# A change to a kernel

A Trainium2 kernel in raw Bass. Each change is traced through the code before it is run; then its result is given, and at the end why.

## The inputs

From the reference program:

~~~python
D_MODEL = 1024
BATCH = 1
SEQ = 512
DEPTH = 1
DEC_BATCH = 8
DEC_SEQ = 1
PAST_LEN = 4096
PAGE_SIZE = 128
MIX_WIDTH = D_MODEL
LRU_WIDTH = MIX_WIDTH // 2
LRU_HEADS = 8
LRU_HEAD_DIM = LRU_WIDTH // LRU_HEADS
CONV_WIDTH = 4
LRU_C = 8.0
MLA_WIDTH = MIX_WIDTH - LRU_WIDTH
MLA_HEADS = 8
QK_NOPE_DIM = 64
QK_ROPE_DIM = 32
QK_HEAD_DIM = QK_NOPE_DIM + QK_ROPE_DIM
V_HEAD_DIM = MLA_WIDTH // MLA_HEADS
Q_LORA_RANK = 256
KV_LORA_RANK = 128
ROPE_THETA = 10000.0
ATTN_SCALE = QK_HEAD_DIM ** -0.5
D_FF = 2816
FFN_CONV_WIDTH = 3
Q_BLOCK = 128
EPS = 1e-6
IN_COLS = 2 * LRU_WIDTH + Q_LORA_RANK + KV_LORA_RANK + QK_ROPE_DIM
IN_SPLITS = (LRU_WIDTH, 2 * LRU_WIDTH, 2 * LRU_WIDTH + Q_LORA_RANK,
             2 * LRU_WIDTH + Q_LORA_RANK + KV_LORA_RANK)
kernel_name = 'hymba_rglru_mla_convffn_adaln_step'
~~~

The reference program's inputs, by name, type and shape:

~~~text
x_prompt: float32 [1, 512, 1024]
x_sample: float32 [8, 1, 1024]
cache_kv_latent: float32 [1, 320, 128, 128]
cache_k_rope: float32 [1, 320, 128, 32]
state_lru_h: float32 [1, 8, 512]
state_lru_conv: float32 [1, 8, 3, 512]
state_ffn_conv: float32 [1, 8, 2, 5632]
page_table: int32 [8, 32]
c_prompt: float32 [1, 1024]
c_sample: float32 [8, 1024]
w_ada: float32 [1, 1024, 6144]
b_ada: float32 [1, 6144]
norm1_g: float32 [1, 1024]
w_in: float32 [1, 1024, 1440]
lru_conv_w: float32 [1, 4, 512]
lru_conv_b: float32 [1, 512]
lru_w_a: float32 [1, 8, 64, 64]
lru_b_a: float32 [1, 512]
lru_w_x: float32 [1, 8, 64, 64]
lru_b_x: float32 [1, 512]
lru_lambda: float32 [1, 512]
q_lora_norm_g: float32 [1, 256]
w_uq: float32 [1, 256, 768]
q_nope_norm_g: float32 [1, 64]
q_rope_norm_g: float32 [1, 32]
kv_lora_norm_g: float32 [1, 128]
k_rope_norm_g: float32 [1, 32]
w_ukv: float32 [1, 128, 1024]
k_nope_norm_g: float32 [1, 64]
lru_out_norm_g: float32 [1, 512]
mla_out_norm_g: float32 [1, 512]
w_o: float32 [1, 1024, 1024]
norm2_g: float32 [1, 1024]
w_up: float32 [1, 1024, 5632]
ffn_conv_w: float32 [1, 3, 5632]
ffn_conv_b: float32 [1, 5632]
w_down: float32 [1, 2816, 1024]
~~~

## The kernel

This version passes the check below. Parts that the changes do not touch are left out, as marked.

~~~python
import math
from contextlib import ExitStack
import concourse.bass as bass
from concourse import mybir
F32 = mybir.dt.float32
FR = mybir.dt.float32r
I32 = mybir.dt.int32
ALU = mybir.AluOpType
ACT = mybir.ActivationFunctionType
AX = mybir.AxisListType
RMAX = bass.bass_isa.ReduceOp.max
P = 128
D = 1024
KT = D // P
NP, NS = 512, 8
T = NP + NS
H = T // 2
LT = 4
LW = LT * P
HEADS = 8
NOPE, ROPE, VD = 64, 32, 64
# ... lines 22 to 100 left out
        self.eng, self.sem, self.n, self.base = eng, sem, 0, 0
# ... lines 102 to 107 left out
    def seq(self, ins):
        self.need(self.did(ins))
# ... lines 110 to 186 left out
J_VP, J_NMLA = job(3), job(7)
# ... lines 188 to 197 left out
def build(nc, t):
    with ExitStack() as ctx:
        def sb(name, shape, dt=F32):
            return ctx.enter_context(nc.sbuf_tensor(name, shape, dt))
# ... lines 202 to 204 left out
        def sem(name):
            return ctx.enter_context(nc.semaphore(name))
# ... lines 207 to 212 left out
        hT = sb("hT", [P, KT, T])
        sq_at = -(-nc.sbuf_base // 32) * 32
        sq = sb("sq", [P, KT, T])
        rs = sb("rs", [P, T])
# ... lines 217 to 229 left out
        RB = sb("RB", [P, RB_SIZE])
# ... lines 231 to 234 left out
        ident, ones = C("ident"), C("ones")
        def pr(name, k=0, n=1, rows=(0, P)):
            return par[rows[0]:rows[1], ROWS[name] + k:ROWS[name] + k + n]
# ... lines 238 to 270 left out
        OL = sb("OL", [P, NS, HEADS])
# ... lines 272 to 282 left out
        wv = RB[:, 3636:3636 + HEADS * VD].rearrange("p (h d) -> p h d", h=HEADS)
# ... lines 284 to 295 left out
        vtok = XX[:, :, 0:HEADS * VD]
        sq_all = sq[:, :, :].rearrange("p k n -> p (k n)")
# ... lines 298 to 302 left out
        lru_sq = hT[:, LT:KT, :]
# ... lines 304 to 316 left out
        assert 2 * LT * P + 3 * T >= LT * T and 5 * 160 + 2 * LW + 720 >= LT * T
        mxH, mxL = parts_at("mixed", [P, LT, T], rb_at)
        mixed_high = [recH[:, k, :] for k in range(LT)] + [mxH[:, k, :] for k in range(LT)]
        mixed_low = [recL[:, k, :] for k in range(LT)] + [mxL[:, k, :] for k in range(LT)]
        hpt_last = sq[:, 0:4, 0:NP]
# ... lines 322 to 352 left out
        ft_tok = sq[0:4 * FT, :, :].rearrange("p k n -> p (k n)")[:, 1536:1536 + 5 * P]
        assert 2 * FT * P <= KT * T + 1536
        ps = [ctx.enter_context(nc.psum_tensor(f"ps{i}", [P, 2, 512], F32)) for i in range(4)]
        psum_full = [sem(f"psum_full{i}") for i in range(4)]
        psum_free = [sem(f"psum_free{i}") for i in range(4)]
        def halves(j, rows=(0, P)):
            return ps[j % 4][rows[0]:rows[1], :, 0:H]
        def flat(j):
            return ps[j % 4][:, :, :].rearrange("p a b -> p (a b)")
# ... lines 362 to 365 left out
        s_par = sem("params_in")
        s_x = [sem(f"x_in{h}") for h in range(2)]
        s_c = sem("conditions_in")
        s_nsum = sem("squares_added")
        s_ada = [sem(f"w_ada_in{i}") for i in range(4)]
        s_ada2 = [sem(f"w_ada_second_in{i}") for i in range(4)]
# ... lines 372 to 378 stand in the diff
        s_bdz = sem("gate_weights_cleared")
        s_out = sem("outputs_stored")
        s_kept = sem("last_rows_stored")
        s_silu = sem("silu_c_done")
        s_sq = sem("squares_done")
        s_rs = sem("rstd_done")
# ... lines 385 to 391 left out
        s_lru = sem("lru_act_done")
        s_lrud = sem("lru_dve_done")
        s_lrn = sem("recurrence_squares_added")
        s_sp = sem("softplus_done")
        s_g = sem("gelu_done")
        s_kr = sem("k_rope_done")
# ... lines 398 to 414 stand in the diff
        s_row = sem("cache_rows_known")
        s_ada_used = sem("w_ada_chunks_used")
        s_lat = [[sem(f"cached_latents{n}_in{e}") for e in range(2)] for n in range(2)]
        s_krc = [sem(f"cached_keys_in{e}") for e in range(2)]
        s_new = sem("new_tokens_key_steps")
        s_tT = sem("latents_transposed_copied")
        s_lo = sem("latents_low_done")
        s_kw = sem("key_weights_split")
        s_kwq = sem("queries_split")
        s_sqd = sem("key_squares_done")
        s_sqr = sem("key_squares_summed")
# ... lines 426 to 432 stand in the diff
        s_tailz = sem("prob_tails_cleared")
        s_krk = sem("rope_key_rows_set")
        s_msk = sem("scores_masked")
        s_sm = sem("decode_score_steps")
# ... lines 437 to 445 stand in the diff
        s_mhi = sem("mixed_high")
        s_mlo = sem("mixed_low")
        s_wohi = sem("output_weights_high")
        s_wolo = sem("output_weights_low")
        s_wfhi = sem("first_output_weights_high")
# ... lines 451 to 454 left out
        s_ol = sem("samples_latent_mix_done")
# ... lines 456 to 482 left out
        def full(eng, j, lap=0):
            eng.wait_ge(psum_full[j % 4], j // 4 + 1 + lap)
        def claim(eng, j, lap=0):
            if j // 4 >= 1 or not isinstance(lap, int):
                eng.wait_ge(psum_free[j % 4], j // 4 + lap)
        def free_value(j, lap=0):
            return j // 4 + 1 + lap
        def kslot(j):
            return ps[j % 3]
# ... lines 492 to 497 left out
        def bank(name):
            return ps[3][:, BANK[name], :]
# ... lines 500 to 516 left out
        def _(sp):
# ... lines 518 to 559 left out
            def query_weights():
                sp.wait_ge(s_xcd, 1)
                sp.dma_start(WQ, t["w_uq"].rearrange("l (k p) n -> p (l k) n", p=P)).then_inc(s_wq, 16)
                sp.dma_start(wv, t["w_ukv"][0].rearrange("p (h n) -> p h n", h=HEADS)[:, :, NOPE:]).then_inc(s_wq, 16)
# ... lines 564 to 575 left out
            for a in range(5):
                sp.wait_ge(psum_free[(J_LOUT[a]) % 4], free_value(J_LOUT[a]))
# ... lines 578 to 581 left out
            for a in range(5, 7):
                sp.wait_ge(psum_free[(J_LOUT[a]) % 4], free_value(J_LOUT[a]))
# ... lines 584 to 611 left out
            def last_rows():
                sp.wait_ge(psum_free[J_FT % 4], free_value(J_FT))
# ... lines 614 to 625 left out
            for n in range(4):
                sp.wait_ge(psum_free[J_Y[n] % 4], free_value(J_Y[n]))
                sp.dma_start(t["o_y_p"][0, P * n:P * n + P, 0:D - P], y_tok[n][:, 0:D - P]).then_inc(s_out, 16)
            sp.wait_ge(psum_free[J_YL % 4], free_value(J_YL))
            sp.dma_start(t["o_y_p"].rearrange("b (n p) d -> p (b n) d", p=P)[:, :, D - P:D], y_last).then_inc(s_out, 16)
            sp.wait_ge(psum_free[J_YS % 4], free_value(J_YS))
# ... lines 632 to 635 left out
        def _(pool):
            nc.gpsimd.memset(BD[:, :, :, :], 0.0).then_inc(s_bdz, 1)
            def add_squares(first, n, squares, added):
                for k in range(1, n):
                    pool.wait_ge(s_sq, squares + k + 1)
                    if k > 1:
                        pool.wait_ge(s_nsum, added + k - 1)
                    nc.gpsimd.tensor_tensor(sq[:, first, :], sq[:, first, :], sq[:, first + k, :], ALU.add).then_inc(s_nsum, 1)
# ... lines 644 to 666 left out
            for k in range(1, LT):
                pool.wait_ge(s_sq, KT + 4 + k + 1)
                if k > 1:
                    pool.wait_ge(s_lrn, k - 1)
                nc.gpsimd.tensor_tensor(lru_sq[:, 0, :], lru_sq[:, 0, :], lru_sq[:, k, :], ALU.add).then_inc(s_lrn, 1)
# ... lines 672 to 677 left out
            def recurrent_low(k):
# ... lines 679 to 681 left out
                nc.gpsimd.tensor_tensor(mixed_low[k], hT[:, k, :], mixed_high[k].bitcast(F32), ALU.subtract).then_inc(s_rlo, 1)
# ... lines 683 to 686 left out
            pool.wait_ge(s_mix, LT)
            for g in range(2):
                low_latents(0, g)
            for u in range(NS):
                for g in range(NG):
# ... lines 692 to 697 left out
                        low_latents(u + 1, g + 2 - NG)
                    if u == NS - 1 and 2 <= g < 2 + LT:
                        recurrent_low(g - 2)
                    if u == NS - 1 and g >= NG - 2:
                        first_low(g + 2 - NG)
# ... lines 703 to 708 stand in the diff
                    for g in range(2):
                        pool.wait_ge(psum_free[(up_job(2 * e + g)) % 4], free_value(up_job(2 * e + g), i))
                        nc.gpsimd.tensor_copy(UT[:, :, bass.ds(FT * g + 2 * i + e, 1)], UU[e][:, g, NP:UW].unsqueeze(2)).then_inc(s_ut, 1)
        @block.tensor
        def _(pe):
            mm = nc.tensor.matmul
            def tr(out, in_, n):
                return nc.tensor.transpose(out, in_, ident[0:n, 0:n])
            def both(j, lhsT, src, start, stop, rows=(0, P), lap=0):
                for h in range(2):
                    last = mm(ps[j % 4][rows[0]:rows[1], h, 0:H], lhsT, src[:, h * H:(h + 1) * H], start=start, stop=stop)
                return last
            def keep_busy(scratch, n):
                for _ in range(n):
                    mm(scratch, ones, cst[:, 0:2 * P], start=True, stop=True)
            spare = ps[3][:, 1, 0:2 * P]
# ... lines 725 to 728 left out
            last.then_inc(psum_full[J_C % 4], 1)
            def turn_x(k):
                j = J_XT[k]
                claim(pe, j)
# ... lines 733 to 736 left out
                tr(flat(j)[:, NP:T], xs_tok[:, P * k:P * k + P], NS).then_inc(psum_full[j % 4], 1)
            def mod_chunk(n, q, arrived):
                j = J_ROW[n]
                if q == 0:
                    claim(pe, j)
                pe.wait_ge(*arrived)
                for kk in range(2):
                    k = 2 * q + kk
                    for g in range(4):
                        last = mm(flat(j)[32 * g:32 * g + 32, 0:256], cT[:, k, :], ring[:, q if n < 2 else q % 2, kk, 256 * g:256 * g + 256],
                                  start=(k == 0), stop=(k == KT - 1))
                last.then_inc(s_ada_used if q < 3 else psum_full[j % 4], 1)
            def later_chunk(c):
                mod_chunk(2 + c // 4, c % 4, (s_ada2[c % 2], 16 * (c // 2 + 1)))
            def mod_columns(n):
                j = J_COL[n]
                claim(pe, j)
                pe.wait_ge(psum_free[J_ROW[n] % 4], free_value(J_ROW[n]))
                for m in range(2):
                    last = tr(flat(j)[:, P * m:P * m + P], rows_of(n)[:, P * m:P * m + P], P)
                last.then_inc(psum_full[j % 4], 1)
            def norm_sum(j, n, base, first=0):
                claim(pe, j)
                for k in range(n):
                    pe.wait_ge(s_sq, base + k + 1)
                    last = both(j, ones, sq[:, first + k, :], k == 0, k == n - 1)
                last.then_inc(psum_full[j % 4], 1)
            def added_sum(j, tile, nth):
                claim(pe, j)
                pe.wait_ge(s_nsum, nth)
                both(j, ones, sq[:, tile, :], True, True).then_inc(psum_full[j % 4], 1)
            def first_chunk(n, q):
                mod_chunk(n, q, (s_ada[q], 16 * (n + 1)))
            pe.wait_ge(psum_free[J_C % 4], free_value(J_C))
# ... lines 771 to 777 left out
            claim(pe, J_PAR)
            pe.wait_ge(s_par, 16 * 3)
            tr(flat(J_PAR)[:, 0:NROWS], par_rows[0:NROWS, 0, :], NROWS).then_inc(psum_full[J_PAR % 4], 1)
            claim(pe, J_FPAR)
            tr(flat(J_FPAR)[:, 0:88], par_rows[0:88, 1, :], 88)
            tr(flat(J_FPAR)[:, 88:176], par_rows[0:88, 2, :], 88).then_inc(psum_full[J_FPAR % 4], 1)
            claim(pe, J_STATE)
# ... lines 785 to 788 left out
            last.then_inc(psum_full[J_STATE % 4], 1)
# ... lines 790 to 792 left out
            both(J_N1, ones, sq[:, 0, :], True, True).then_inc(psum_full[J_N1 % 4], 1)
# ... lines 794 to 805 left out
            def w_in(n):
# ... lines 807 to 816 left out
                last.then_inc(psum_full[j % 4], 1)
# ... lines 818 to 825 left out
            for g in range(2):
                for k in range(LT):
# ... lines 828 to 830 left out
                    both(j, BD[:, g, k, :], XC[:, k, :], True, True).then_inc(psum_full[j % 4], 1)
# ... lines 832 to 834 left out
            mm(flat(J_GR)[:, 0:ROPE], ones[NOPE:QK, :], gdiag, start=True, stop=True).then_inc(psum_full[J_GR % 4], 1)
# ... lines 836 to 839 left out
            last.then_inc(psum_full[J_WT % 4], 1)
# ... lines 841 to 854 left out
            pe.wait_ge(s_sq, KT + 4)
            both(j, C("blk", QK, R)[:, NOPE:QK], sq[NOPE:QK, 3, :], True, True, R).then_inc(psum_full[j % 4], 1)
# ... lines 857 to 859 left out
            def queries(a):
# ... lines 861 to 866 left out
                last.then_inc(psum_full[j % 4], 1)
            def keys_and_values(a):
# ... lines 869 to 871 left out
                mm(flat(j)[:, 512:1024], kvT[:, P * a:P * a + P], wv, start=True, stop=True).then_inc(psum_full[j % 4], 1)
# ... lines 873 to 879 left out
            last.then_inc(psum_full[J_QS % 4], 1)
# ... lines 881 to 883 left out
            both(j, C("perm", QK, R)[:, NOPE:QK], krT[NOPE:QK, :], True, True, R).then_inc(psum_full[j % 4], 1)
# ... lines 885 to 925 left out
            mm(flat(J_SPREAD)[:, 0:NS * HEADS], C("spread", P, R), QRS[NOPE:QK, :, :], start=True, stop=True).then_inc(psum_full[J_SPREAD % 4], 1)
# ... lines 927 to 933 left out
            both(J_NLRU, ones, lru_sq[:, 0, :], True, True).then_inc(psum_full[J_NLRU % 4], 1)
# ... lines 935 to 999 left out
            def new_token_keys():
                bclaim("nk", 0)
                mm(bank("nk")[0:NS, :], kvT[:, NP:T], wkn[:, :], start=True, stop=True).then_inc(is_full("nk"), 1)
# ... lines 1003 to 1006 left out
            def spread_max(u):
                bclaim("mb", u)
                pe.wait_ge(s_am, u)
                mm(bank("mb")[:, 0:HEADS], ones[0:HEADS, :], dmax, start=True, stop=True).then_inc(is_full("mb"), 1)
            def pv(u):
                e = (u - 1) % 2
                bclaim("pv", u)
                pe.wait_ge(s_pd, u)
# ... lines 1015 to 1032 left out
            def unit(u):
                e = u % 2
                pe.wait_ge(s_kwq, 2 * (u + 1))
                for g in range(NG):
# ... lines 1037 to 1043 left out
                    for n in range(GT[g]):
                        j = key_job(u, "k", 4 * g + n)
                        kclaim(j)
                        if n == 0:
                            mm(kslot(j)[:, 0, KWW:KWW + 4 * HEADS], turned[:, r, 4 * P:5 * P], QBD[:, u, :, :], start=True, stop=True)
                        products = ((latH, kwH), (latH, kwL), (latL, kwH))
                        for i, (a, b) in enumerate(products):
                            for h in range(2):
                                last = mm(kslot(j)[:, h, 0:KWW], a[:, r, P * n:P * n + P], b[:, e, h, :],
# ... lines 1053 to 1085 left out
            def out_products(m, k):
                j = J_WO[m]
                for n, (w, src) in enumerate(((wo_high[m], mixed_high), (wo_high[m], mixed_low), (wo_low[m], mixed_high))):
                    last = both(j, w[:, k, :], src[k], k == 0 and n == 0, k == KT - 1 and n == 2)
                if k == KT - 1:
                    last.then_inc(psum_full[j % 4], 1)
# ... lines 1092 to 1096 left out
            def recurrent_part(m, ks):
                if ks[0] == 0:
                    if m < 3:
                        pe.wait_ge(key_free[m], (KEY_JOBS - m + 2) // 3)
                    claim(pe, J_WO[m])
# ... lines 1102 to 1112 left out
            recurrent_part(2, (0,))
            bfree(pe, "mb", NS)
            bfree(pe, "pv", NS)
            j = J_VP
            claim(pe, j)
            for n in range(NS):
# ... lines 1119 to 1133 stand in the diff
                out_products(3, k)
            for m in range(4, KT):
                claim(pe, J_WO[m])
                out_weights(m)
                for k in range(KT):
                    out_products(m, k)
            claim(pe, J_N2)
            pe.wait_ge(s_nsum, KT - 2)
            both(J_N2, ones, sq[:, 0, :], True, False)
            pe.wait_ge(s_sq, 2 * KT + 12)
            both(J_N2, ones, sq[:, KT - 1, :], False, True).then_inc(psum_full[J_N2 % 4], 1)
            j = J_FST
            claim(pe, j)
# ... lines 1147 to 1151 left out
            last.then_inc(psum_full[j % 4], 1)
            def up_products(e, g, k):
                last = three(up_job(2 * e + g), wuH, wuL, KT * g + k, hH, hL, k, k == 0, k == KT - 1)
                if k == KT - 1:
                    last.then_inc(psum_full[up_job(2 * e + g) % 4], 1)
            def up_start(e, g, i):
                claim(pe, up_job(2 * e + g), i)
# ... lines 1159 to 1179 left out
            def first_columns(first):
                pe.wait_ge(s_x2, KT - 1)
                for n in range(first, first + 2):
                    j = J_Y[n]
                    claim(pe, j)
                    for k in range(KT - 1):
                        last = tr(flat(j)[:, P * k:P * k + P], xT[:, k, P * n:P * n + P], P)
                    last.then_inc(psum_full[j % 4], 1)
            for m in range(KT):
                j = J_DOWN[m]
                claim(pe, j)
# ... lines 1191 to 1199 left out
                last.then_inc(psum_full[j % 4], 1)
                if m == 1:
                    pe.wait_ge(s_ut, 2 * FT)
                    claim(pe, J_FT)
                    for q in range(5):
                        last = tr(flat(J_FT)[0:4 * FT, P * q:P * q + P], UT[:, 2 * q:2 * q + 2, :].rearrange("p i m -> p (i m)"), P)
                    last.then_inc(psum_full[J_FT % 4], 1)
            claim(pe, J_YS)
# ... lines 1208 to 1213 left out
            last.then_inc(psum_full[J_YL % 4], 1)
            tr(flat(J_YS)[0:NS, D - P:D], xT[:, KT - 1, NP:T], P).then_inc(psum_full[J_YS % 4], 1)
        @block.scalar
        def _(act):
            A = nc.scalar.activation
            st = Steps(act, s_act)
            epsc = small[:, 0:1]
            def rstd(j, width, rows=(0, P), lap=0, dst=None):
                full(act, j, lap)
                dst = rs[rows[0]:rows[1], :] if dst is None else dst
                A(two(dst), halves(j, rows), ACT.Ln, bias=epsc[rows[0]:rows[1], :], scale=1.0 / width).then_inc(psum_free[j % 4], 1)
                act.wait_ge(psum_free[j % 4], free_value(j, lap))
                return A(dst, dst, ACT.Exp, scale=-0.5)
# ... lines 1227 to 1231 left out
            A(gmod[:, :, :].rearrange("p k n -> p (k n)"), flat(J_C)[:, 0:72], ACT.Tanh, scale=0.5).then_inc(s_silu, 1)
            nc.scalar.preload_act_table_set("natural_log_exp_and_others")
            for k in range(KT):
                j = J_XT[k]
                act.wait_ge(psum_free[j % 4], free_value(j))
                A(sq[:, k, :], xT[:, k, :], ACT.Square).then_inc(s_sq, 1)
            def in_high(n):
# ... lines 1239 to 1241 left out
                A(wiH[:, n % 2, :, :], RA[:, n % 3, :, :], ACT.Copy).then_inc(s_wihi, 1)
            rstd(J_N1, D).then_inc(s_rs, 1)
            in_high(0)
            act.wait_ge(s_shift, 1)
            for k in range(KT):
                act.wait_ge(s_hp, k + 1)
                A(hH[:, k, 0:NP], h1[:, k, 0:NP], ACT.Identity, bias=modT[:, k, 0:1]).then_inc(s_h, 1)
# ... lines 1249 to 1251 left out
            A(small[:, 8:12], small[:, 4:8], ACT.Exp, scale=-1.0).then_inc(s_sp, 1)
            for n in range(2, 6):
                in_high(n)
            def latent(m, dst):
# ... lines 1256 to 1258 left out
                A(two(dst), halves(j, rows), ACT.Copy).then_inc(psum_free[j % 4], 1)
                act.wait_ge(psum_free[j % 4], free_value(j))
                A(sq[rows[0]:rows[1], m - 8, :], dst, ACT.Square).then_inc(s_sq, 1)
# ... lines 1262 to 1265 left out
            for g, dst in ((0, TA), (1, TI)):
                for k in range(LT):
                    j = J_GATE[g * LT + k]
                    full(act, j)
                    A(two(dst[:, k, :]), halves(j), ACT.Tanh, bias=small[:, 20 + 4 * g + k:21 + 4 * g + k],
                      scale=0.5).then_inc(psum_free[j % 4], 1)
            for k in range(LT):
                act.wait_ge(psum_free[(J_GATE[k]) % 4], free_value(J_GATE[k]))
            full(act, J_WT)
            A(keyT[0:NOPE, :], flat(J_WT)[0:NOPE, :], ACT.Copy).then_inc(psum_free[J_WT % 4], 1)
# ... lines 1276 to 1279 left out
            for k in range(LT):
                A(TA[:, k, :], TA[:, k, :], ACT.Tanh, bias=small[:, 28 + k:29 + k], scale=small[:, 28 + k:29 + k]).then_inc(s_ta, 1)
# ... lines 1282 to 1284 left out
            rstd(J_NQ, QL, dst=sq[:, 0, :]).then_inc(s_rs, 1)
            latent(11, krT[NOPE:QK, :])
            in_high(9)
            rstd(J_NKV, KV, dst=sq[:, 1, :]).then_inc(s_rs, 1)
# ... lines 1289 to 1292 left out
            def gate_branch(k):
                j = J_WIN[LT + k]
                full(act, j)
                A(two(GG[:, k, :]), halves(j), ACT.Copy).then_inc(psum_free[j % 4], 1)
            gate_branch(0)
            in_high(10)
            rstd(J_KR[0], 1, (NOPE, QK), dst=sq[NOPE:QK, 2, :]).then_inc(s_rs, 1)
            act.wait_ge(s_tiny, 2)
            A(TA[:, :, :], TA[:, :, :], ACT.Exp, scale=0.5).then_inc(s_lru, 1)
            gate_branch(1)
            in_high(11)
            def prep_squares(j, dst, w):
                full(act, j)
                A(dst[:, 0:w], flat(j)[:, 0:w], ACT.Square).then_inc(s_psq, 1)
            def prep_rstd(i, w):
# ... lines 1308 to 1310 left out
                A(r, r, ACT.Exp, scale=-0.5).then_inc(s_prs, 1)
# ... lines 1312 to 1322 left out
            def key_squares(a):
                prep_squares(J_KV[a], key_sq[a % 2], 512)
                A(vtok[:, a, :], flat(J_KV[a])[:, 512:1024], ACT.Copy).then_inc(s_vtok, 1)
            def lru_squares(first):
                for k in range(first, first + 2):
                    A(lru_sq[:, k, :], GG[:, k, :], ACT.Square).then_inc(s_sq, 1)
            gate_branch(3)
            for k in range(LT):
                act.wait_ge(psum_free[J_WIN[LT + k] % 4], free_value(J_WIN[LT + k]))
            A(GG[:, :, :], GG[:, :, :], ACT.Gelu_apprx_tanh).then_inc(s_g, 1)
            nc.scalar.preload_act_table_set("natural_log_exp_and_others")
            def stored_rows(a):
# ... lines 1335 to 1339 left out
                A(otok[0:n, a, :], flat(j)[0:n, 0:KV + ROPE], ACT.Copy).then_inc(psum_free[j % 4], 1)
            def stored_columns(n, w):
                j = J_LOUT[5 + n]
                full(act, j)
                A(lout[0:w, n, :], flat(j)[0:w, 0:LW], ACT.Copy).then_inc(psum_free[j % 4], 1)
# ... lines 1345 to 1358 left out
            rstd(J_NLRU, LW).then_inc(s_rs, 1)
# ... lines 1360 to 1362 left out
            def rstd_keys(u):
                e = (u - 1) % 2
                act.wait_ge(s_sqr, KTILES * u)
                A(ssd[e], ssd[e], ACT.Ln, bias=epsc, scale=1.0 / NOPE).then_inc(s_act2, 1)
                act.wait_ge(s_act2, u)
                A(ssd[e], ssd[e], ACT.Exp, scale=-0.5).then_inc(s_drs, 1)
            def probs(u):
                e = (u - 1) % 2
                bfree(act, "mb", u)
                A(snd[e], snd[e], ACT.Exp, scale=SCALE).then_inc(s_dp, 1)
            def latents(u, g):
# ... lines 1374 to 1376 left out
                A(turned[:, r, :], kflat(j)[:, 0:5 * P], ACT.Copy).then_inc(s_tT, 1)
                A(latH[:, r, :], kflat(j)[:, 0:4 * P], ACT.Copy).then_inc(key_free[j % 3], 1)
            def head_in(u, name, dst, rows):
                bfull(act, name, u)
                if name == "qt":
                    ins = A(dst[0:rows, :], bank(name)[0:rows, :], ACT.Identity, bias=small[0:rows, 1:2], scale=qscale[0:rows, :])
                else:
                    ins = A(dst[0:rows, :], bank(name)[0:rows, :], ACT.Copy)
                ins.then_inc(is_free(name), 1)
            def head_probs(u, name, blocks):
                at = 0
                act.wait_ge(s_nm, 4 * u + PPOS[blocks[-1]] + 1)
                for n in blocks:
                    w = P * (n + 1)
                    ins = A(hp[:, POFF[n]:POFF[n] + w], bank(name)[:, at:at + w], ACT.Exp, bias=nm[:, n:n + 1], scale=SCALE, accum_out=l_[:, n:n + 1])
                    at += w
                ins.then_inc(is_free(name), 1)
            def mixed(u):
                r = VD * (u % 2)
                bfull(act, "mix", u)
                out = hT[r:r + VD, LT + u // 2, 0:NP].rearrange("p (n q) -> p n q", n=4)
                halves_of = bank("mix")[:, 0:2 * P].rearrange("p (n q) -> p n q", n=2)
                A(out[:, 0:4:3, :], halves_of[0:VD], ACT.Copy)
                A(out[:, 1:3, :], halves_of[VD:2 * VD], ACT.Copy).then_inc(is_free("mix"), 1)
            def unit(u):
                for g in range(NG):
# ... lines 1403 to 1406 left out
                    for n in range(GT[g]):
# ... lines 1408 to 1412 left out
                        A(sqd[(KTILES * u + c) % 3].rearrange("p (h n) -> p h n", h=2), kslot(j)[:, :, 0:4 * NOPE], ACT.Square).then_inc(s_sqd, 1)
                        if n == 0:
                            w = HEADS * GT[g]
                            A(srd[u % 2][:, HEADS * c:HEADS * c + w], kflat(j)[:, KWW:KWW + w], ACT.Copy)
                        A(snd[u % 2][:, HEADS * c:HEADS * c + HEADS].rearrange("p (g h) -> p g h", g=2),
                          kslot(j)[:, :, 4 * NOPE:KWW], ACT.Copy).then_inc(key_free[j % 3], 1)
# ... lines 1419 to 1428 left out
                        if (g, n) == (5, 0) and u == 0:
                            bfull(act, "nk", 0)
                            A(new_sq, bank("nk")[0:NS, :], ACT.Square).then_inc(is_free("nk"), 1)
                        if (g, n) == (6, 2) and u == 0:
                            act.wait_ge(s_new, 1)
                            A(new_rstd, new_rstd, ACT.Ln, bias=epsc[0:NS, :], scale=1.0 / NOPE).then_inc(s_new, 1)
                            act.wait_ge(s_new, 2)
                            A(new_rstd, new_rstd, ACT.Exp, scale=-0.5).then_inc(s_new, 1)
# ... lines 1437 to 1446 left out
            def recurrent_high(k):
                act.wait_ge(s_mix, LT)
                A(mixed_high[k], hT[:, k, :], ACT.Copy).then_inc(s_rhi, 1)
            def first_high(m):
                bfull(act, "pv", NS - 1)
                act.wait_ge(s_wo[m], 16)
                A(wo_high[m], woR[m], ACT.Copy).then_inc(s_wfhi, 1)
            full(act, J_LOUT[6])
            act.wait_ge(s_krk, 1)
            for g in range(2):
                latents(0, g)
# ... lines 1458 to 1463 stand in the diff
                if m >= 4:
                    full(act, J_WO[m - 2])
# ... lines 1466 to 1479 stand in the diff
                    full(act, before, lap)
                A(wuH[:, KT * g:KT * g + KT, :], wup[:, c, KT * g:KT * g + KT, :], ACT.Copy).then_inc(s_whi, 1)
            for k in range(KT):
                if k + 4 < KT:
                    out_high(k + 4)
                act.wait_ge(s_x1, k + 1)
                A(sq[:, k, :], xT[:, k, :], ACT.Square).then_inc(s_sq, 1)
# ... lines 1487 to 1490 left out
            act.wait_ge(s_mix, 2 * LT)
            rstd(J_N2, D).then_inc(s_rs, 1)
            for k in range(KT):
                act.wait_ge(s_hp, KT + k + 1)
                A(hH[:, k, 0:NP], h2[:, k, 0:NP], ACT.Identity, bias=modT[:, 3 * KT + k, 0:1]).then_inc(s_h, 1)
            act.wait_ge(s_pads, 2)
            def evacuate(m, i, e, g):
# ... lines 1498 to 1500 left out
                A(two(UU[e % 2][:, g, 2:UW]), halves(j), ACT.Copy).then_inc(psum_free[j % 4], 1)
            def down_high(m):
# ... lines 1503 to 1507 left out
                for a, b in PIECES:
                    A(wdH[m % 2][:, a:b, :], wdn[:, m % 2, a:b, :], ACT.Copy).then_inc(s_whi, 1)
# ... lines 1510 to 1529 left out
            for m in range(1, KT):
                down_high(m)
                if m == 3:
                    full(act, J_FT)
                    A(ft_tok, flat(J_FT)[0:4 * FT, 0:5 * P], ACT.Copy).then_inc(psum_free[J_FT % 4], 1)
            for n in (1, 3):
                j = J_Y[n]
                full(act, j)
                A(y_tok[n][:, 0:D - P], flat(j)[:, 0:D - P], ACT.Copy).then_inc(psum_free[j % 4], 1)
            full(act, J_YS)
            A(y_tok[4][0:NS, :], flat(J_YS)[0:NS, :], ACT.Copy).then_inc(psum_free[J_YS % 4], 1)
        @block.vector
        def _(dve):
            V = nc.vector
            st = Steps(dve, s_dve)
            MUL, ADD, SUB = ALU.mult, ALU.add, ALU.subtract
            def copy_out(j, dst, src, ready=None):
                full(dve, j)
                V.tensor_copy(dst, src).then_inc(psum_free[j % 4], 1)
                dve.wait_ge(psum_free[j % 4], free_value(j))
# ... lines 1550 to 1569 left out
            def add_square(k):
                dve.wait_ge(s_sq, k + 1)
                if k > 1:
                    dve.wait_ge(s_n1, k - 1)
                V.tensor_tensor(sq[:, 0, :], sq[:, 0, :], sq[:, k, :], ADD).then_inc(s_n1, 1)
# ... lines 1575 to 1588 left out
            dve.wait_ge(psum_free[J_COL[0] % 4], free_value(J_COL[0]))
            V.scalar_tensor_tensor(gmod[:, :, :], modT[:, KT:2 * KT, :], 1.0,
                                   pr("norm1_g", 0, KT).unsqueeze(2).to_broadcast([P, KT, 9]), ADD, MUL).then_inc(s_gain, 1)
            dve.wait_ge(s_gain, 1)
            def scaled_input(k):
                V.scalar_tensor_tensor(h1[:, k, 0:NP], xT[:, k, 0:NP], gmod[:, k, 0:1], rs[:, 0:NP], MUL, MUL).then_inc(s_hp, 1)
            def input_low(k):
                dve.wait_ge(s_h, k + 1)
                V.scalar_tensor_tensor(h1L[:, k, 0:NP], h1[:, k, 0:NP], modT[:, k, 0:1], hH[:, k, 0:NP].bitcast(F32), ADD, SUB).then_inc(s_hlo, 1)
            def in_low(n):
                dve.wait_ge(s_wihi, n + 1)
                V.tensor_tensor(wiL[:, n, :, :], RA[:, n, :, :], wiH[:, n, :, :].bitcast(F32), SUB).then_inc(s_wilo, 1)
            dve.wait_ge(s_rs, 1)
# ... lines 1602 to 1612 left out
            dve.wait_ge(psum_free[J_COL[1] % 4], free_value(J_COL[1]))
# ... lines 1614 to 1616 left out
            V.tensor_tensor(h1L[:, :, NP:T], dec, hH[:, :, NP:T].bitcast(F32), SUB).then_inc(s_dec, 1)
# ... lines 1618 to 1642 left out
            V.tensor_scalar(small[:, 24:28], pr("lru_b_x", 0, 4), 0.5, None, MUL).then_inc(s_sp, 1)
            full(dve, J_WIN[0])
            pads = st.did(V.memset(XX[:, :, 0:3], 0.0))
            for k in range(LT):
# ... lines 1647 to 1649 left out
                dve.wait_ge(psum_free[j % 4], free_value(j))
# ... lines 1651 to 1766 left out
            for e in range(2):
                V.tensor_tensor(kwL[:, e, :, 0:4 * NOPE], wk2, kwH[:, e, :, 0:4 * NOPE].bitcast(F32), SUB).then_inc(s_kw, 1)
# ... lines 1769 to 1778 left out
            def prep_keys(a):
# ... lines 1780 to 1782 left out
                V.tensor_tensor(ktok[:, a, :].rearrange("p (h d) -> p h d", d=NOPE), flat(j)[:, 0:512].rearrange("p (h d) -> p h d", d=NOPE),
                                rr[a % 2][:, 0:HEADS].unsqueeze(2).to_broadcast([P, HEADS, NOPE]), MUL).then_inc(s_ktok, 1)
# ... lines 1785 to 1812 left out
            dve.wait_ge(psum_free[J_SPREAD % 4], free_value(J_SPREAD))
# ... lines 1814 to 1817 left out
            def lru_normed():
                for k in range(LT):
                    V.scalar_tensor_tensor(hT[:, k, :], GG[:, k, :], pr("lru_out_norm_g", k), rs[:, :], MUL, MUL).then_inc(s_mix, 1)
# ... lines 1821 to 1838 left out
            def shift(u):
                e = (u - 1) % 2
                bfull(dve, "mb", u)
                V.tensor_tensor(by_key(snd[e]), by_key(snd[e]), bank("mb")[:, 0:HEADS].unsqueeze(1).to_broadcast([P, ALLT, HEADS]), SUB).then_inc(is_free("mb"), 1)
            def prob_sums(u):
                e = (u - 1) % 2
                dve.wait_ge(s_dp, u)
                V.tensor_reduce(pd[e], snd[e].rearrange("p (c h) -> p h c", h=HEADS), AX.X, ADD).then_inc(s_pd, 1)
# ... lines 1847 to 1850 left out
            def split_queries(u):
# ... lines 1852 to 1855 left out
                V.tensor_tensor(kwL[:, e, :, 4 * NOPE:KWW], q, kwH[:, e, :, 4 * NOPE:KWW].bitcast(F32), SUB).then_inc(s_kwq, 1)
# ... lines 1857 to 1881 left out
            def new_token_column():
# ... lines 1883 to 1885 left out
                st.seq(V.tensor_tensor(own, nope, new_rstd.unsqueeze(1).to_broadcast([NS, NS, HEADS]), MUL))
                st.seq(V.tensor_tensor(own, own, rope, ADD))
                st.seq(V.tensor_tensor(own, own, new_mask.unsqueeze(2).to_broadcast([NS, NS, HEADS]), ADD))
# ... lines 1889 to 1941 left out
            dve.wait_ge(s_rs, 5)
            lru_normed()
            for u in range(NS):
                unit(u)
            scores_max(NS)
            head_max(NS)
            shift(NS)
# ... lines 1949 to 1955 stand in the diff
            out_low(2)
            finish(NS)
            dve.wait_ge(s_olr, 1)
            bfree(dve, "pv", NS)
            V.tensor_tensor(OL[:, :, :].rearrange("p b h -> p (b h)"), flat(J_VP)[:, 0:NS * HEADS],
                            DEN[:, :, :].rearrange("p b h -> p (b h)"), MUL).then_inc(s_ol, 1)
            full(dve, J_VP)
# ... lines 1963 to 1973 stand in the diff
                b0, b1 = ps[j % 4][:, 0, 0:H], ps[j % 4][:, 1, 0:NP - H]
                V.tensor_tensor(d8[:, m, :], ps[j % 4][:, 1, NP - H:H], modT[:, gate + m, 1:9], MUL).then_inc(s_d8, 1)
                v = st.did(V.scalar_tensor_tensor(xT[:, m, 0:H], b0, g, xT[:, m, 0:H], MUL, ADD))
                V.scalar_tensor_tensor(xT[:, m, H:NP], b1, g, xT[:, m, H:NP], MUL, ADD).then_inc(psum_free[j % 4], 1)
                dve.wait_ge(s_d8, nth)
                st.need(v)
                dve.wait_ge(psum_free[j % 4], free_value(j))
                V.tensor_tensor(xT[:, m, NP:T], xT[:, m, NP:T], d8[:, m, :], ADD).then_inc(done, 1)
            def up_low(c, g, nth):
                dve.wait_ge(s_whi, nth)
                V.tensor_tensor(wuL[:, KT * g:KT * g + KT, :], wup[:, c, KT * g:KT * g + KT, :],
                                wuH[:, KT * g:KT * g + KT, :].bitcast(F32), SUB).then_inc(s_wlo, 1)
# ... lines 1986 to 1993 left out
            st.seq(V.tensor_tensor(gmod[:, :, :], gmod[:, :, :], pr("norm2_g", 0, KT).unsqueeze(2).to_broadcast([P, KT, 9]), MUL))
            dve.wait_ge(s_rs, 7)
            def scaled(k):
                V.scalar_tensor_tensor(h2[:, k, 0:NP], xT[:, k, 0:NP], gmod[:, k, 0:1], rs[:, 0:NP], MUL, MUL).then_inc(s_hp, 1)
            def normed_low(k):
                dve.wait_ge(s_h, KT + k + 1)
                V.scalar_tensor_tensor(hL[:, k, 0:NP], h2[:, k, 0:NP], modT[:, 3 * KT + k, 0:1], hH[:, k, 0:NP].bitcast(F32), ADD, SUB).then_inc(s_hlo, 1)
            dec = h2[:, :, NP:T]
            scaled(0)
            st.seq(V.tensor_tensor(dec, xT[:, :, NP:T], rs[:, NP:T].unsqueeze(1).to_broadcast([P, KT, NS]), MUL))
# ... lines 2004 to 2007 left out
            V.tensor_tensor(hL[:, :, NP:T], dec, hH[:, :, NP:T].bitcast(F32), SUB).then_inc(s_dec2, 1)
# ... lines 2009 to 2013 left out
            for h in range(2):
                ins = V.tensor_copy(FS[:, :, NS * h:NS * h + NS].rearrange("p m n -> p n m"),
                                    ps[J_FST % 4][:, h, 0:2 * FT * NS].rearrange("p (n m) -> p n m", n=NS))
                st.did(ins) if h == 0 else ins.then_inc(psum_free[J_FST % 4], 1)
            dve.wait_ge(psum_free[J_FST % 4], free_value(J_FST))
# ... lines 2019 to 2021 left out
            def down_low(m):
                for n, (a, b) in enumerate(PIECES):
                    dve.wait_ge(s_whi, 2 * FT + 3 * m + n + 1)
                    V.tensor_tensor(wdL[m % 2][:, a:b, :], wdn[:, m % 2, a:b, :],
                                    wdH[m % 2][:, a:b, :].bitcast(F32), SUB).then_inc(s_wlo, 1)
            def mlp(i, e, left):
# ... lines 2028 to 2032 left out
                for g in range(2):
                    j = up_job(2 * e + g)
                    dve.wait_ge(psum_free[j % 4], free_value(j, i))
# ... lines 2036 to 2050 left out
                V.tensor_tensor(lo, CV[0], hi.bitcast(F32), SUB).then_inc(s_hid, 1)
# ... lines 2052 to 2101 left out
~~~

## The check

Each version is built for the chip and then run in the instruction-level simulator with its race detector on. The run must end, and the outputs must be finite and agree with the reference within bounds. A version can fail by a data race, a semaphore race, a deadlock, NaN or inf, wrong values, a read of memory that it has not written, or a refusal by the build. The simulator fills memory that was never written with NaN and refuses most reads of bytes that still belong to an earlier tile.

## Change 1, to the kernel above

~~~diff
--- before.py
+++ after.py
@@ -372,7 +372,6 @@
         s_hp = sem("h_scaled")
         s_shift = sem("norm1_shift_known")
         s_gain = sem("norm1_gains_known")
-        s_hq = sem("h_scaled_by_gpsimd")
         s_tiny = sem("mult_argument_done")
         s_win = [sem(f"w_in_in{i}") for i in range(3)]
         s_bd = sem("gate_weights_in")
@@ -398,17 +397,7 @@
         s_ql = sem("q_latent_normed")
         s_kvn = sem("kv_latent_normed")
         s_mix = sem("mixed_done")
-        s_hw = [sem(f"head_weights_in{e}") for e in range(2)]
         s_wo = [sem(f"w_o_in{e}") for e in range(3)]
-        s_qsq = sem("q_squares_done")
-        s_qrs = sem("q_rstd_done")
-        s_qn = sem("q_normed")
-        s_qr = sem("q_rotated")
-        s_ksq = sem("k_squares_done")
-        s_krs = sem("k_rstd_done")
-        s_kn = sem("k_head_done")
-        s_gq = sem("q_times_k_gain_done")
-        s_wt = sem("key_projection_turned")
         s_nm = sem("row_max_done")
         s_pn = sem("probs_normed")
         s_pt = sem("page_table_in")
@@ -426,7 +415,6 @@
         s_drs = sem("key_rstd_done")
         s_mx = sem("partition_max_done")
         s_am = sem("all_max_done")
-        s_sh = sem("scores_shifted")
         s_dp = sem("decode_probs_done")
         s_pd = sem("decode_prob_sums_done")
         s_wkn = sem("key_weights_in")
@@ -437,9 +425,15 @@
         s_d8 = sem("decode_residual_scaled")
         s_pads = sem("conv_pads_cleared")
         s_ut = sem("last_rows_kept")
-        s_wv = sem("value_weights_in")
         s_qbd = sem("decode_rope_queries_done")
         s_x1 = sem("x1_done")
+        s_msum = sem("mixed_squares_added")
+        s_mch = sem("mixed_squares_summed")
+        s_ssq = sem("samples_mixed_squares_done")
+        s_srs = sem("samples_mixed_rstd_done")
+        s_smix = sem("samples_mixed_done")
+        s_smhi = sem("samples_mixed_high")
+        s_smlo = sem("samples_mixed_low")
         s_wup = [sem(f"w_up_in{e}") for e in range(2)]
         s_whi = sem("mlp_weights_high")
         s_wlo = sem("mlp_weights_low")
@@ -703,6 +697,12 @@
                     if 0 < u < NS - 1 and g == 3:
                         bfull(pool, "pv", u)
                         cached_latents((u + 1) % 2, u + 1)
+            pool.wait_ge(s_pd, NS)
+            for k in range(1, LT):
+                pool.wait_ge(s_sq, KT + 8 + k + 1)
+                if k > 1:
+                    pool.wait_ge(s_msum, k - 1)
+                nc.gpsimd.tensor_tensor(sq[:, 0, 0:NP], sq[:, 0, 0:NP], sq[:, k, 0:NP], ALU.add).then_inc(s_msum, 1)
             add_squares(0, KT - 1, KT + 12, 0)
             with pool.Fori(0, FT // 2) as i:
                 for e in range(2):
@@ -1119,15 +1119,25 @@
                 last = mm(flat(j)[:, HEADS * n:HEADS * n + HEADS], OLR[:, n, :], C("pick", HEADS), start=True, stop=True)
             last.then_inc(s_olr, 1)
             recurrent_part(2, (1,))
+            pe.wait_ge(s_msum, LT - 1)
+            for h in range(2):
+                last = mm(ps[j % 4][:, h, 256:512], ones, sq[:, 0, 256 * h:256 * h + 256], start=True, stop=True)
+            last.then_inc(s_mch, 1)
             pe.wait_ge(s_ol, 1)
             for h in range(HEADS):
                 last = mm(flat(j)[VD * (h % 2):VD * (h % 2) + VD, 512 + NS * (h // 2):512 + NS * (h // 2) + NS], wv[:, h, :], OL[:, :, h], start=True, stop=True)
             last.then_inc(psum_full[j % 4], 1)
             recurrent_part(2, (2, 3))
-            norm_sum(J_NMLA, LT, KT + 8)
+            claim(pe, J_NMLA)
+            pe.wait_ge(s_ssq, 1)
+            for k in range(LT):
+                last = mm(flat(J_NMLA)[:, 0:NS], ones, sq[:, k, NP:T], start=(k == 0), stop=(k == LT - 1))
+            last.then_inc(psum_full[J_NMLA % 4], 1)
             recurrent_part(3, range(LT))
             for k in range(LT, KT):
                 pe.wait_ge(s_mlo, k - LT + 1)
+                if k == LT:
+                    pe.wait_ge(s_smlo, 1)
                 for m in range(3):
                     out_products(m, k)
             for k in range(LT, KT):
@@ -1458,6 +1468,8 @@
             for u in range(NS):
                 unit(u)
             rstd_keys(NS)
+            for k in range(LT):
+                A(sq[:, k, 0:NP], hT[:, LT + k, 0:NP], ACT.Square).then_inc(s_sq, 1)
             probs(NS)
             def out_high(m):
                 act.wait_ge(s_wo[m % 3], 16 * (m // 3 + 1))
@@ -1466,14 +1478,26 @@
                 A(wo_high[m], woR[m % 3], ACT.Copy).then_inc(s_wohi, 1)
             out_high(2)
             out_high(3)
+            act.wait_ge(s_mch, 1)
+            rsp = rs[:, 0:NP]
+            st.seq(A(rsp.rearrange("p (a n) -> p a n", a=2), ps[J_VP % 4][:, :, 256:512], ACT.Ln, bias=epsc, scale=1.0 / LW))
+            A(rsp, rsp, ACT.Exp, scale=-0.5).then_inc(s_rs, 1)
             act.wait_ge(psum_free[J_VP % 4], free_value(J_VP))
-            for k in range(LT):
-                A(sq[:, k, :], hT[:, LT + k, :], ACT.Square).then_inc(s_sq, 1)
+            A(sq[:, 0:LT, NP:T], hT[:, LT:KT, NP:T], ACT.Square).then_inc(s_ssq, 1)
+            def mixed_part(k):
+                act.wait_ge(s_mix, k + 1)
+                A(mixed_high[k][:, 0:NP], hT[:, k, 0:NP], ACT.Copy).then_inc(s_mhi, 1)
             act.wait_ge(s_mix, LT)
-            rstd(J_NMLA, LW).then_inc(s_rs, 1)
-            for k in range(LT, KT):
-                act.wait_ge(s_mix, k + 1)
-                A(mixed_high[k], hT[:, k, :], ACT.Copy).then_inc(s_mhi, 1)
+            mixed_part(LT)
+            mixed_part(LT + 1)
+            full(act, J_NMLA)
+            A(rs[:, NP:T], flat(J_NMLA)[:, 0:NS], ACT.Ln, bias=epsc, scale=1.0 / LW).then_inc(psum_free[J_NMLA % 4], 1)
+            act.wait_ge(psum_free[J_NMLA % 4], free_value(J_NMLA))
+            A(rs[:, NP:T], rs[:, NP:T], ACT.Exp, scale=-0.5).then_inc(s_srs, 1)
+            mixed_part(LT + 2)
+            mixed_part(LT + 3)
+            act.wait_ge(s_smix, 1)
+            A(mxH[:, :, NP:T], hT[:, LT:KT, NP:T], ACT.Copy).then_inc(s_smhi, 1)
             def up_high(c, g, loads, before=None, lap=0):
                 act.wait_ge(s_wup[c], 32 * loads)
                 if before is not None:
@@ -1949,7 +1973,7 @@
             prob_sums(NS)
             def low_part(k):
                 dve.wait_ge(s_mhi, k - LT + 1)
-                V.tensor_tensor(mixed_low[k], hT[:, k, :], mixed_high[k].bitcast(F32), SUB).then_inc(s_mlo, 1)
+                V.tensor_tensor(mixed_low[k][:, 0:NP], hT[:, k, 0:NP], mixed_high[k][:, 0:NP].bitcast(F32), SUB).then_inc(s_mlo, 1)
             def out_low(m):
                 dve.wait_ge(s_wohi, m - 1)
                 V.tensor_tensor(wo_low[m], woR[m % 3], wo_high[m].bitcast(F32), SUB).then_inc(s_wolo, 1)
@@ -1963,11 +1987,17 @@
             V.tensor_copy(hT[:, LT:KT, NP:T], flat(J_VP)[:, 512:512 + LT * NS].rearrange("p (k n) -> p k n", n=NS)).then_inc(psum_free[J_VP % 4], 1)
             out_low(3)
             dve.wait_ge(s_rs, 6)
-            for k in range(LT + 1):
-                if k < LT:
-                    V.scalar_tensor_tensor(hT[:, LT + k, :], hT[:, LT + k, :], pr("mla_out_norm_g", k), rs[:, :], MUL, MUL).then_inc(s_mix, 1)
+            for k in range(LT):
+                V.scalar_tensor_tensor(hT[:, LT + k, 0:NP], hT[:, LT + k, 0:NP], pr("mla_out_norm_g", k), rs[:, 0:NP], MUL, MUL).then_inc(s_mix, 1)
                 if k > 0:
                     low_part(LT + k - 1)
+            hs = hT[:, LT:KT, NP:T]
+            dve.wait_ge(s_srs, 1)
+            st.seq(V.tensor_tensor(hs, hs, rs[:, NP:T].unsqueeze(1).to_broadcast([P, LT, NS]), MUL))
+            V.tensor_tensor(hs, hs, pr("mla_out_norm_g", 0, LT).unsqueeze(2).to_broadcast([P, LT, NS]), MUL).then_inc(s_smix, 1)
+            low_part(KT - 1)
+            dve.wait_ge(s_smhi, 1)
+            V.tensor_tensor(mxL[:, :, NP:T], hs, mxH[:, :, NP:T].bitcast(F32), SUB).then_inc(s_smlo, 1)
             def residual(j, m, gate, done, nth):
                 g = modT[:, gate + m, 0:1]
                 full(dve, j)
~~~

### Trace

1. The diff in order.
 - Semaphores: drops `s_hq`, `s_hw`, `s_qsq`, `s_qrs`, `s_qn`, `s_qr`, `s_ksq`, `s_krs`, `s_kn`, `s_gq`, `s_wt`, `s_sh`, `s_wv`; adds `s_msum`, `s_mch`, `s_ssq`, `s_srs`, `s_smix`, `s_smhi`, `s_smlo`.
 - Pool: three adds into `sq[:, 0, 0:NP]` before `add_squares(0, KT-1, ...)`.
 - PE: two ones-matmuls into `ps[J_VP % 4][:, h, 256:512]`; `J_NMLA` shrinks to the 8 sample columns; a wait on `s_smlo`.
 - ACT: prompt-column squares move ahead of `probs(NS)`; Ln reads `ps[J_VP % 4][:, :, 256:512]`; sample columns get their own square, rstd and high part.
 - DVE: `low_part` and the gain cover 0:NP; samples follow through `hs`.

2. Are the removed names used? No printed line uses any of them. Lines left out could, and nothing there can be checked. Net, the semaphore count falls.

3. ACT squares: `A(sq[:, k, 0:NP], hT[:, LT + k, 0:NP], ACT.Square)` now precedes J_VP. The target bytes are exactly `hpt_last = sq[:, 0:4, 0:NP]`. Could PE still read the last head's probabilities? `mixed(u)` has `bfull(act, "mix", u)` before its copies, so the last mix product is complete once ACT has passed the last `mixed`. Between that and the squares, `rstd_keys(NS)` waits `s_act2` for its own Ln; ScalarE is strict FIFO, so the `mixed` writes to `hT` are also complete. Closed, given that the last `mixed` lies in the units, as no printed line after them calls it.

4. Counts. The new squares raise `s_sq` from KT+8 to KT+12. Pool waits KT+10, KT+11, KT+12 for k = 1, 2, 3, and between adds `s_msum` 1 and 2. PE waits `s_msum` 3. The later `add_squares` base KT+12 still fits. `s_rs`: the prompt Exp gives 6, matching `dve.wait_ge(s_rs, 6)`; the sample Exp uses `s_srs`, so `rstd(J_N2)` remains 7.

5. Reuse of `sq` and `rs`. The later squares into `sq[:, k, :]` come after ACT has waited `s_mch` (PE has read tile 0) and `full(act, J_NMLA)` (PE has read NP:T). The pool adds are behind `s_mch` too. Does the Ln overwrite `rs` while `lru_normed` reads it? Pool waited `s_mix >= LT` before its loop, and Pool's adds lead to `s_mch`. Closed.

6. Deadlock check. ACT runs squares, `probs(NS)`, `out_high(2)`, `out_high(3)`, then waits `s_mch`. Pool needs `s_pd` NS, which DVE gives after `s_dp`; none of these waits on `s_mch`. DVE at k=1 waits `s_mhi` 1, at k=2 `s_mhi` 2, at k=3 `s_mhi` 3. ACT gives 1 and 2, then waits for J_NMLA, which needs `s_ssq` and the J_VP copy, both earlier. It gives `s_srs`, then 3 and 4, then waits `s_smix`; DVE gives that after `s_srs`. DVE then takes `s_mhi` 4 and `s_smhi`, and PE takes `s_smlo`. No cycle among printed lines.

7. Sample columns. DVE copies J_VP into `hT[:, LT:KT, NP:T]`; ACT waits `psum_free[J_VP % 4]` before its Square. The two `hs` multiplies have `st.seq` between, and the low part waits `s_smhi`. Both halves of each mixed tile are written before `out_products(m, k)` for k >= LT. Sums over 4 tiles with scale 1/LW are right for both column sets.

8. PSUM layout of J_VP. One 2 KiB bank holds 512 fp32, so `ps[j % 4][:, 0, 256:512]` shares bank 0 with `flat(j)[:, 0:NS * HEADS]`, columns 0:64, and `[:, 1, 256:512]` shares bank 1 with `flat(j)[:, 512:512 + LT * NS]`. Does `start=True` destroy anything? The Trainium skill's PSUM page says it clears bits over the bank, not data; every J_VP product is complete in one matmul, so values survive.

9. Bank order, PE against DVE. After `last.then_inc(s_olr, 1)`, DVE waits `s_olr` and runs the `OL` product reading bank 0, which gives `s_ol`. PE meanwhile waits only `s_msum >= LT - 1` and writes bank 0 columns 256:512; `pe.wait_ge(s_ol, 1)` stands after that write. Does `s_msum` imply the OL read? Pool waits `s_pd`, raised by `prob_sums(NS)`, earlier on DVE than the read, and ACT squares that do not follow it. `recurrent_part(2, (1,))` has lines left out, but the DVE work it would need, `out_low(2)`, also precedes the OL read. Nothing printed orders this PE write against the DVE read in the same bank and partitions.

10. Bank order, PE and DVE against ACT. `last.then_inc(s_mch, 1)` releases ACT's Ln, which reads both banks, 512 values per partition. PE then waits only `s_ol` and writes bank 1 at columns 0:32. Does PE wait for the Ln? No: the Ln increments only ACT's step semaphore, and `s_ssq` is awaited later, before J_NMLA. The DVE `tensor_copy` out of bank 1 follows `psum_full`, with no wait on the Ln either. By the ScalarE page an ACTIVATE of this size lasts around 0.6 us, while eight 8-column matmuls are at the small-matmul floor, about 25 ns each, so overlap is likely. The bytes are disjoint, but the PSUM page says a same bank and quadrant access by two engines collides even at disjoint columns, and must be guarded by bank.

11. The following claim of the same PSUM slot. J_NMLA writes columns 0:8 after the psum_free from DVE and after `s_ssq`, which is behind the completed Ln. That one is ordered, so the hazard is confined to the J_VP window.

12. Operand legality. fp32 ACT reads from PSUM, Pool adds in SBUF only, `mxH[:, :, NP:T]` and the two-dimensional broadcasts are all ordinary forms. N is 256 per matmul, within one bank. Nothing to refuse.

13. Weighing. Arithmetic, semaphore counts, byte-level order and progress hold. The fault is sharing J_VP's banks between PE writes and unordered DVE or ACT reads: first the possible one at `OL`, then the likely one between the Ln and the value products. If only byte overlap counts, the version passes; if banks count, it is a conflict. The forecast is a PSUM bank conflict, with moderate confidence.

Verdict before the run: it fails with a data race (chance of passing: 45 in 100).

### Result

The version failed with a data race.

~~~text
PsumBankConflict: PSUM bank conflict (core 0): DVE READ(ps3) and the earlier PE WRITE(ps3) both use PSUM bank 6, partitions 0-31, and nothing orders them: the earlier instruction is PE instruction #3476 and engine DVE is only synchronized with PE instructions through #3469.
Prior Instruction I-5078 :  PE Matmult wait:S[mixed_squares_added]>=3 out=[dt.float32@ps3_set+256:[[1024, 128], [1, 256]]] in=[dt.float32@sq_set:[[4160, 128], [1, 256]], dt.float32@cst_set+128:[[1945, 128], [1, 128]]] start_tensor_calc=True stop_tensor_calc=True tile_size=(128, 128) tile_position=(0, 0) 
Current Instruction I-10466 : DVE TensorTensor wait:S[head_bank_free1]>=65 out=[dt.float32@OL_set:[[64, 128], [1, 64]]] in=[dt.float32@ps3_set:[[1024, 128], [1, 64]], dt.float32@DEN_set:[[64, 128], [1, 64]]] op=AluOpType.mult  update:S[samples_latent_mix_done]++1
~~~

## Trying a fix

Step 9 found it: the `mixed_squares_added` matmul, PE #3476, writes ps3 column 256, bank 6, while the `OL` read knows PE only through #3469. `s_ol` must precede that write. Step 10's Ln needs the same guard: `s_rs` at 6 before the value products.

~~~diff
--- before.py
+++ after.py
@@ -1120,9 +1120,10 @@
             last.then_inc(s_olr, 1)
             recurrent_part(2, (1,))
+            pe.wait_ge(s_ol, 1)
             pe.wait_ge(s_msum, LT - 1)
             for h in range(2):
                 last = mm(ps[j % 4][:, h, 256:512], ones, sq[:, 0, 256 * h:256 * h + 256], start=True, stop=True)
             last.then_inc(s_mch, 1)
-            pe.wait_ge(s_ol, 1)
+            pe.wait_ge(s_rs, 6)
             for h in range(HEADS):
                 last = mm(flat(j)[VD * (h % 2):VD * (h % 2) + VD, 512 + NS * (h // 2):512 + NS * (h // 2) + NS], wv[:, h, :], OL[:, :, h], start=True, stop=True)
~~~

`s_ol` completes the DVE read before the sums. The sixth `s_rs` comes from the Exp, which follows the finished Ln, so the value products and the DVE copy find both banks idle. PE now also depends on `out_high(3)`, whose load rests on left-out SP lines; a cycle there is unlikely. The seventh `s_rs` needs later PE work, so the count is safe. A conflict hidden behind the first stop is the main remaining risk. Chance of passing: 83 in 100.

The patched version passed the check.

The pass confirms the two waits together; neither ran alone, and the patched version was not run on a chip. No run reported step 10's conflict. The patch cures the fault. It gives up overlap of the prompt sums with the `OL` product, and of the value products with the Ln. Awaiting `s_rs` at 6 also waits for the Exp, a little more than the banks need. The forecast on `out_high(3)` and its load guesses at left-out lines.

## Why change 1 failed

Deciding rule, from the message and the PSUM page: order accesses by bank and quadrant, even at disjoint columns. Before the change no J_VP product stood between `s_olr` and `s_ol`, and ACT read no J_VP result from `ps3`. The page reports PSUM_COLLISION and wrong reads for a TensorE write against a VectorE read that overlap in time, so on a chip the results can be wrong (not run there).

The trace in hindsight. The forecast was right. Step 9 decided it and names the reported pair. Step 10 is false in "an ACTIVATE of this size lasts around 0.6 us": `bias=epsc` is a `[128,1]` pointer operand, so the ScalarE page gives 280 + 0.833 × 512, about 706 ns. Its 25 ns per matmul also leaves out the load of a new `wv[:, h, :]` for each of the eight products. Its overlap argument survives both. Step 10's second fault, the Ln against the value products and the copy, was not reported; the patched version orders both behind the Exp. The result settles step 13's doubt whether banks or only bytes count. Steps 3 and 9 lean on left-out lines, for the last `mixed` call and the waits of `recurrent_part`.

To carry over. When a change parks a new matmul result in spare columns of a PSUM tile already in use, check per 2 KiB bank and quadrant that a semaphore orders it with every other engine's access there, disjoint columns included.
